# A change to a kernel

A Trainium2 kernel in raw Bass. Each change is traced through the code before it is run; then its result is given, and at the end why.

## The inputs

From the reference program:

~~~python
D_MODEL = 1024
BATCH = 1
SEQ = 1024
DEPTH = 2
N_MIX = 2
N_RWKV = (DEPTH + 1) // 2
N_ATTN = DEPTH // 2
N_VRES = max(N_RWKV - 1, 0)
RWKV_HEAD = 64
RWKV_HEADS = D_MODEL // RWKV_HEAD
DECAY_LORA = 64
ICLR_LORA = 64
VRES_LORA = 32
GATE_LORA = 128
GN_EPS = 64e-5
HEAD_DIM = 64
N_Q_HEADS = D_MODEL // HEAD_DIM
N_KV_HEADS = 4
GROUP = N_Q_HEADS // N_KV_HEADS
QKV_DIM = (N_Q_HEADS + 2 * N_KV_HEADS) * HEAD_DIM
WINDOW = 128
BLOCK = 128
ROPE_THETA = 500000.0
ROPE_DIM = HEAD_DIM // 4
D_FF = ((8 * D_MODEL // 3 + 255) // 256) * 256
RMS_EPS = 1e-6
kernel_name = "hybrid_rwkv7_swa_sink_swiglu_sandwich"
_drawn_inputs = setup_inputs
def setup_inputs(seed: int = 0) -> dict:
    key = jax.random.key(seed)
    ks = iter(jax.random.split(key, 40))
    D, H, N = D_MODEL, RWKV_HEADS, RWKV_HEAD
    nrm = lambda shape, scale: scale * jax.random.normal(next(ks), shape, jnp.float32)
    return {
        "x": nrm((BATCH, SEQ, D), 1.0),
        "norm_g": 1.0 + nrm((DEPTH, 4, D), 0.05),
        "rwkv_x_mix": jax.random.uniform(next(ks), (N_RWKV, 6, D), jnp.float32),
        "rwkv_w_rkv": nrm((N_RWKV, 3, D, D), D ** -0.5),
        "rwkv_w0": jax.random.uniform(next(ks), (N_RWKV, D), jnp.float32, -6.5, -1.5),
        "rwkv_w1": nrm((N_RWKV, D, DECAY_LORA), D ** -0.5),
        "rwkv_w2": nrm((N_RWKV, DECAY_LORA, D), 0.1 * DECAY_LORA ** -0.5),
        "rwkv_a0": nrm((N_RWKV, D), 0.1),
        "rwkv_a1": nrm((N_RWKV, D, ICLR_LORA), D ** -0.5),
        "rwkv_a2": nrm((N_RWKV, ICLR_LORA, D), 0.5 * ICLR_LORA ** -0.5),
        "rwkv_v0": 1.0 + nrm((N_VRES, D), 0.1),
        "rwkv_v1": nrm((N_VRES, D, VRES_LORA), D ** -0.5),
        "rwkv_v2": nrm((N_VRES, VRES_LORA, D), 0.5 * VRES_LORA ** -0.5),
        "rwkv_g1": nrm((N_RWKV, D, GATE_LORA), D ** -0.5),
        "rwkv_g2": nrm((N_RWKV, GATE_LORA, D), GATE_LORA ** -0.5),
        "rwkv_k_k": 0.85 + nrm((N_RWKV, D), 0.05),
        "rwkv_k_a": 1.0 + nrm((N_RWKV, D), 0.05),
        "rwkv_r_k": -0.04 + nrm((N_RWKV, H, N), 0.05),
        "rwkv_lnx_w": 1.0 + nrm((N_RWKV, D), 0.05),
        "rwkv_lnx_b": nrm((N_RWKV, D), 0.02),
        "rwkv_w_o": nrm((N_RWKV, D, D), D ** -0.5),
        "attn_w_qkv": nrm((N_ATTN, D, QKV_DIM), D ** -0.5),
        "attn_b_qkv": nrm((N_ATTN, QKV_DIM), 0.02),
        "attn_sinks": nrm((N_ATTN, N_Q_HEADS), 1.0),
        "attn_w_o": nrm((N_ATTN, N_Q_HEADS * HEAD_DIM, D), (N_Q_HEADS * HEAD_DIM) ** -0.5),
        "attn_b_o": nrm((N_ATTN, D), 0.02),
        "ffn_w_gate_up": nrm((DEPTH, D, 2 * D_FF), D ** -0.5),
        "ffn_w_down": nrm((DEPTH, D_FF, D), D_FF ** -0.5),
    }
def setup_inputs(seed=0):
    import zlib
    import numpy as np
    out = dict(_drawn_inputs(seed))
    spreads = {}
    factors = {'rwkv_w1': 8.0, 'rwkv_w2': 8.0, 'attn_sinks': 6.84}
    for name, (base, spread) in spreads.items():
        noise = np.random.default_rng([zlib.crc32(name.encode()), seed]).standard_normal(out[name].shape)
        drawn = base * np.exp(spread * noise) if base else spread * noise
        out[name] = __import__('jax').numpy.asarray(drawn.astype(out[name].dtype))
    for name, factor in factors.items():
        out[name] = (out[name] * factor).astype(out[name].dtype)
    return out
~~~

## The kernel

This version passes the check below. Parts that the changes do not touch are left out, as marked.

~~~python
from contextlib import ExitStack
import numpy as np
import concourse.bass as bass
from concourse import mybir
F32 = mybir.dt.float32
F32R = mybir.dt.float32r
ALU = mybir.AluOpType
ACT = mybir.ActivationFunctionType
AX_X = mybir.AxisListType.X
LN_EXP = "natural_log_exp_and_others"
P = 128
D = 1024
T = 1024
KT = D // P
HALF = 512
D_FF = 2816
FG = D_FF // (2 * P)
HD = 64
C = 64
NHP = D // P
# ... lines 21 to 26 left out
LN_SHIFT = 17
N_RKV, N_LORA, N_WO = 0, 24, 27
N_F0 = N_WO + 8
N_QKV = N_F0 + 6 * FG
# ... lines 31 to 36 stand in the diff
def shape_constants():
    i = np.arange(P)
    same = lambda n: (i[:, None] // n) == (i[None, :] // n)
    up = i[None, :] > i[:, None]
# ... lines 41 to 53 left out
    for h in (0, HD):
        for d in range(rope // 2):
            lo, hi = h + d, h + d + rope // 2
# ... lines 57 to 65 left out
    m0 = np.where(band & (kj >= P), 0, far).astype(np.float32)
    at = np.concatenate([cos, sin, perm, m0, m], 1).astype(np.float32)
    return base, rw, at
def build_program(nc, xT, wt, par, lora2, cbase, crw, cat, out):
    ctx = ExitStack()
    with ctx:
        def keep(stack, name, shape, dt=F32):
            return stack.enter_context(nc.sbuf_tensor(name, shape, dt))
        def sem(name):
            return ctx.enter_context(nc.semaphore(name))
        xh = keep(ctx, "xh", [P, KT, T], F32R)
        xl = keep(ctx, "xl", [P, KT, T], F32R)
# ... lines 78 to 80 left out
        sqb = keep(ctx, "sqb", [P, 2, T])
        tmp = keep(ctx, "tmp", [P, 2, T])
        cb = keep(ctx, "cb", [P, 3 * P])
        pr = keep(ctx, "pr", [P, NPAR])
        ident, ones, blk = (cb[:, i * P:(i + 1) * P] for i in range(3))
        rstd = keep(ctx, "rstd", [P, T])
        ps = ctx.enter_context(nc.psum_tensor("ps", [P, 4, T], F32))
# ... lines 88 to 94 left out
        lor = keep(s_ab, "lor", [P, 3, T])
        s_a = ExitStack()
        h = keep(s_a, "h", [P, KT, T + 1])
        xx = keep(s_a, "xx", [P, KT, T])
        ost = keep(s_a, "ost", [P, 2, T])
# ... lines 100 to 140 left out
        T0, T1, T2, T3 = (sqb[:, i // 2, (i % 2) * HALF:(i % 2) * HALF + HALF] for i in range(4))
        T4, T5, T6, T7 = (tmp[:, i // 2, (i % 2) * HALF:(i % 2) * HALF + HALF] for i in range(4))
        rkv_d = nc.dram_tensor("rkv_scratch", [3, NHP, P, T], F32).ap()
        x_d = nc.dram_tensor("x_scratch", [P, KT, T], F32).ap()
        c_in, a_in = sem("const_loaded"), sem("phase_const_loaded")
# ... lines 146 to 152 stand in the diff
        h_ready, xx_ready = sem("h_ready"), sem("shift_diff_ready")
        o_full, o_dma = [sem("spill0_full"), sem("spill1_full")], [sem("spill0_written"), sem("spill1_written")]
        lo_ready = sem("lora_ready")
        res_done = sem("residual_done")
        sg_ready, up_mul, hid_hi, hid_ready = (sem(n) for n in ("silu_ready", "hidden_ready", "hidden_hi_ready", "hidden_split"))
        dn_full, dn_evac, y_zero = sem("down_full"), sem("down_added"), sem("y_zeroed")
        st_full = [sem(f"st{i}_full") for i in range(14)]
        st_evac = [sem(f"st{i}_evac") for i in range(14)]
        dt_ready, x1_ready = sem("Dt_ready"), sem("X1_ready")
        e_ready = sem("E_ready")
        rhs_full, rhs_sbr, sa_full, sa_sbr, ds_full, s_ready = (sem(n) for n in (
            "rhs_full", "rhs_copied", "sa_full", "sa_copied", "chunk_done", "state_ready"))
        l_in, lg_in, r_in, k_in = sem("l2_loaded"), sem("l2g_loaded"), sem("r_loaded"), sem("k_loaded")
        v_in = [sem("v_loaded0"), sem("v_loaded1")]
        zw_f, za_f, mean_f, ss_f, var_f, g_f, bon_f = (sem(n + "_full") for n in ("zw", "za", "mean", "ss", "var", "g", "bonus"))
        zw_e, za_e, mean_e, ss_e, var_e, g_e, bon_e = (sem(n + "_read") for n in ("zw", "za", "mean", "ss", "var", "g", "bonus"))
        ksq_r, s_r, sm_r, P_r, ssm_r, rinv_r, prep_done, rk_r, sp_ready = (sem(n) for n in (
            "key_square", "decay_sum", "decay_sum_prev", "decays", "ss_clamped", "key_rnorm", "prep_done", "rk_ready", "state_decayed"))
        y_sb, yc_r, ysq_r, yrs_r, z_r, zhi_r, z_ready = (sem(n) for n in (
            "y_copied", "y_centred", "y_square", "y_rstd", "z_ready", "z_hi", "z_split"))
        pq_r = sem("post_params")
        y_tile, pp_r = sem("y_tile_done"), sem("prep_params")
        raw_r, rot_f, rot_r = sem("qkv_raw"), sem("rotated_full"), sem("rope_done")
        vtr_f, vtr_r, kd_r, pad_r = sem("v_transposed"), sem("v_tokens"), sem("keys_ready"), sem("kv_padded")
        s_f, sm_m, nm_r, p_r, p_n, pt_f, pt_r, o_f, o_r = (sem(n) for n in (
            "scores_full", "scores_masked", "max_ready", "probs_ready", "probs_normed",
            "pT_full", "pT_copied", "o_full", "o_hi"))
        oz_r, den_r = sem("o_split"), sem("denominators_ready")
        st_out = sem("out_written")
        class Own:
            def __init__(self, eng, s):
                self.eng, self.s, self.n, self.r = eng, s, 0, 0
            def link(self, ins):
                self.n += 1
                ins.then_inc(self.s, 1)
                self.eng.wait_ge(self.s, self.r + self.n)
        def bank(b):
            return ps[:, b // 2, (b % 2) * HALF:(b % 2) * HALF + HALF]
        def halves():
            return [(0, HALF), (HALF, T)]
        def inv_bank(s, g):
            return (2 * s + g) % 3
        def prior(s, g):
            e = 2 * s + g
            if e >= 3:
# ... lines 198 to 203 stand in the diff
        def _(sp):
            sp.dma_start(cb[:], cbase).then_inc(c_in, 16)
            sp.dma_start(pr[:], par).then_inc(c_in, 16)
            sp.dma_start(wst[:, 0, :], wt[0]).then_inc(w_dma[0], 16)
            sp.dma_start(wst[:, 1, :], wt[1]).then_inc(w_dma[1], 16)
            with sp.Fori(0, (N_ALL - 3) // 2) as i:
                for u in range(2):
                    sp.wait_ge(w_split, 2 * i + u + 1)
# ... lines 212 to 230 stand in the diff
            def load_piece(hp, pc, first):
                r = 2 * hp + pc
                if not first:
                    pool.wait_ge(prep_done, r)
# ... lines 235 to 243 left out
                pool.dma_start(rin[:], rkv_d[0, hp][:, cols]).then_inc(r_in, 16)
                pool.dma_start(kin[:], rkv_d[1, hp][:, cols]).then_inc(k_in, 16)
                pool.dma_start(vin[:, pc, :], rkv_d[2, hp][:, cols]).then_inc(v_in[pc], 16)
# ... lines 247 to 250 left out
            def merge_masks(k, a, nopr):
                for g in range(2):
# ... lines 253 to 255 left out
                    for lv in range(3):
                        ins = pool.tensor_tensor(Et[g][:, lv], Sm[a][g][:, :, 0, :],
# ... lines 258 to 273 left out
            with pool.Fori(1, NHP - 1) as hp:
                body(hp, False, False)
            body(NHP - 1, False, True)
            pool.wait_ge(z_ready, 16)
# ... lines 278 to 289 stand in the diff
            pool.memset(kd[:, :, 0:P], 0.0)
            pool.memset(vt[:, 0, :, :], 0.0).then_inc(pad_r, 1)
            for it in range(NB * NKV):
                pool.wait_ge(den_r, it + 1)
                for i in range(4):
                    p_i = sc[:, it % 3, i * 2 * P:(i + 1) * 2 * P]
                    ins = pool.tensor_scalar(p_i, p_i, st[:, it % 3, 5, i:i + 1], None, ALU.mult)
# ... lines 297 to 323 stand in the diff
                    for lo, hi in halves():
                        ins = pe.matmul(ps[:, 3, lo:hi], ones, sqb[:, kt % 2, lo:hi],
                                        start=(kt == 0), stop=(kt == KT - 1))
                    ins.then_inc(sq_used, 1)
            stats(0)
            def rkv(j, t, r):
# ... lines 330 to 336 stand in the diff
                with pe.Fori(0, 2) as i:
                    for t in range(4):
                        rkv(j, t, i)
# ... lines 340 to 346 stand in the diff
                b = bank(inv_bank(s, g))
                ps_, pg, back = prior(s, g)
                if not (back and nopr):
                    pe.wait_ge(st_evac[ps_], 2 * (k - back) + pg + 1)
                cols = slice(a * 256 + g * P, a * 256 + g * P + P)
                if s < 2:
                    hh = slice(HD * s, HD * s + HD)
                    for i, L in enumerate((Bt, Kt)):
# ... lines 355 to 453 left out
            def post(e, p, hp, pc, alone):
# ... lines 455 to 467 left out
                else:
# ... lines 469 to 472 left out
                    mm(bank(B_AUX1), l2g[:], lor[:, 2, cols], True).then_inc(g_f, 1)
# ... lines 474 to 510 left out
            pe.wait_ge(lo_ready, 3)
# ... lines 512 to 516 left out
            with pe.Fori(1, NHP - 1) as hp:
# ... lines 518 to 520 left out
                post(e, 15, NHP - 1, 1, 2)
            def project(n0, m0):
                for t in range(8):
# ... lines 524 to 537 stand in the diff
                                                start=(kt == 0 and j == 0), stop=(kt == KT - 1 and j == 2))
                    ins.then_inc(w_used, 1)
                def down(G, n, ws, cc, buf, gated):
                    pe.wait_ge(w_split, n + 1)
                    for m in range(4):
                        if cc == 0 and gated:
                            pe.wait_ge(sg_ready if m % 2 == 0 else up_mul, 2 * (G + 1) + m // 2 + 1)
                        else:
                            pe.wait_ge(dn_evac, 8 * G + 4 * cc + m - 3)
                        for kk in range(2):
                            pe.wait_ge(hid_ready, 2 * G + kk + 1)
# ... lines 549 to 553 left out
                        ins.then_inc(dn_full, 1)
                G = FG * L
                for t in range(4):
                    gate_up(n0 + t, (s0 + t) % 2, t)
                for t in range(4):
                    pe.wait_ge(sg_ready if t % 2 == 0 else up_mul, 2 * G + t // 2 + 1)
# ... lines 560 to 562 left out
                def group(g, n, buf):
                    for t in range(4):
                        pe.wait_ge(dn_evac, 8 * (g - 2) + 4 + t + 1)
                        gate_up(n + t, (s0 + t) % 2, t)
                    down(g - 1, n + 4, s0, 0, 1 - buf, True)
                    down(g - 1, n + 5, 1 - s0, 1, 1 - buf, True)
                with pe.Fori(0, (FG - 3) // 2) as i:
                    for v in range(2):
                        group(2 * i + G + 2 + v, 12 * i + n0 + 10 + 6 * v, v)
                group(G + FG - 1, n0 + 4 + 6 * (FG - 2), 0)
# ... lines 573 to 580 stand in the diff
                n = N_QKV + l
                dense(n, 0, l % 2, None, 7 * KT)
            def turn(l):
                sl = 2 + l % 2
                pe.wait_ge(mm_evac, 8 + l + 1)
# ... lines 586 to 639 left out
                if it >= 1:
                    values(it - 1)
                probs(it)
# ... lines 643 to 652 stand in the diff
            def w_round(n, r, after):
                act.wait_ge(w_dma[n % 2], 8 * r + 16 * (n // 2 + 1))
# ... lines 655 to 702 stand in the diff
                b = bank(inv_bank(s, g))
                act.wait_ge(st_full[s], 2 * k + g + 1)
                if s == 2:
                    if not (type(k) is int and k < 2):
# ... lines 707 to 716 left out
                act.activation(dst, b[:, 0:n], ACT.Copy).then_inc(st_evac[s], 1)
            def scan(f, hp, u, first):
# ... lines 719 to 723 left out
                if ph == 0:
                    act.wait_ge(rhs_full, n + 1)
                    act.activation(rhs_sb[tp, :], b[tp, 0:P], ACT.Copy).then_inc(rhs_sbr, 1)
                elif ph == 1:
# ... lines 728 to 730 left out
                    act.activation(SA[g][tp, :], b[tp, P:2 * P], ACT.Copy).then_inc(sa_sbr, 1)
            def prep(e, r, hp, pc):
                if e == 0:
# ... lines 734 to 739 left out
                    act.activation(T0, bank(B_AUX0), ACT.Sigmoid, bias=pcp[:, 0:1]).then_inc(zw_e, 1)
                    act.wait_ge(za_f, r + 1)
                    act.activation(T5, bank(B_AUX1), ACT.Sigmoid, bias=pcp[:, 1:2]).then_inc(za_e, 1)
                    act.preload_act_table_set(LN_EXP)
                    act.wait_ge(k_in, 16 * (r + 1))
                    act.activation(T6, kin[:], ACT.Square, scale=pcp[:, 2:3]).then_inc(ksq_r, 1)
# ... lines 746 to 751 left out
                else:
                    act.wait_ge(ss_e, r + 1)
                    own.link(act.activation(T6, T6, ACT.Ln, scale=float(2 ** LN_SHIFT)))
                    act.activation(T6, T6, ACT.Exp, scale=-0.5, bias=pr[:, KSH:KSH + 1]).then_inc(rinv_r, 1)
            def post(e, p, hp, pc):
                if e == 0:
                    act.wait_ge(y_tile, 4 * (p + 1))
                    act.activation(ysb[:], bank(B_Y), ACT.Copy).then_inc(y_sb, 1)
                elif e == 1:
                    act.wait_ge(yc_r, p + 1)
                    act.activation(psq, ysb[:], ACT.Square).then_inc(ysq_r, 1)
# ... lines 763 to 766 left out
                else:
                    act.wait_ge(z_r, p + 1)
                    act.activation(xh[:, hp, pc * HALF:(pc + 1) * HALF], zt, ACT.Copy).then_inc(zhi_r, 1)
# ... lines 770 to 802 left out
            n, per = own.n, 4
            with act.Fori(1, NHP - 1) as hp:
                own.r = per * hp - per
                body(hp, False, False)
            assert own.n == n + per
            own.n, own.r = n + per * (NHP - 2), 0
# ... lines 809 to 815 stand in the diff
                    if bias is None:
                        ins = act.activation(y[:, t, :], ps[:, t % 4, :], ACT.Copy)
# ... lines 818 to 828 stand in the diff
                def silu(g, i, count):
                    act.wait_ge(w_used, count)
                    if not (type(g) is int and g == 0):
                        act.wait_ge(up_mul, 2 * g + i - 1)
                    act.activation(sqb[:, i, :], ps[:, 2 * i, :], ACT.Silu).then_inc(sg_ready, 1)
                def hidden(g, i, buf):
                    act.wait_ge(up_mul, 2 * g + i + 1)
                    act.activation(hidh[:, buf, i, :], tmp[:, i, :], ACT.Copy).then_inc(hid_hi, 1)
                G = FG * L
# ... lines 838 to 845 left out
                def group(g, n, r, u, prev, buf):
# ... lines 847 to 855 left out
                    w_round(n + 6, r, (dn_full, 8 * (g - 1) + 4))
                group(G + 1, n0 + 4, 0, used + 4, (w_used, used + 4), 1)
                with act.Fori(0, (FG - 3) // 2) as i:
                    for v in range(2):
                        g = 2 * i + G + 2 + v
                        group(g, n0 + 10 + 6 * v, 12 * i, 8 * i + used + 8 + 4 * v, (dn_full, 8 * (g - 2) + 8), v)
# ... lines 862 to 875 stand in the diff
                act.wait_ge(w_used, U0 + l + 1)
                if l >= 2:
                    act.wait_ge(rot_r, l - 1)
                act.activation(tmp[:, l % 2, :], ps[:, l % 2, :], ACT.Identity,
                               bias=pr[:, BQKV + l:BQKV + l + 1]).then_inc(mm_evac, 1)
            def v_out(l):
                act.wait_ge(rot_f, l + 1)
                kv = 2 * (l - 10)
                act.activation(vt[:, 1:NB + 1, kv:kv + 2, :].rearrange("p n a b -> p n (a b)"),
                               ps[:, 2 + l % 2, :].rearrange("p (n c) -> p n c", c=P), ACT.Copy).then_inc(rot_r, 1)
# ... lines 886 to 895 left out
            def soft(it):
# ... lines 897 to 899 left out
                for i in range(4):
                    ins = act.activation(sc[:, b, i * 2 * P:(i + 1) * 2 * P], sc[:, b, i * 2 * P:(i + 1) * 2 * P], ACT.Exp,
                                         bias=st[:, b, 1, i:i + 1], accum_out=st[:, b, 2, i:i + 1])
                ins.then_inc(p_r, 1)
            def turned(it):
# ... lines 905 to 907 left out
                act.activation(pT[:].rearrange("p a b -> p (a b)"), ps[:, 2, :], ACT.Copy).then_inc(pt_r, 1)
            def o_hi(it):
                n, kv = it // NKV, it % NKV
                act.wait_ge(o_f, it + 1)
                act.activation(xh[:, 2 * kv:2 * kv + 2, n * P:(n + 1) * P],
                               bank(6 + it % 2)[:, 0:2 * P].rearrange("p (a b) -> p a b", b=P), ACT.Copy).then_inc(o_r, 1)
# ... lines 914 to 917 left out
            for it in range(IT):
                if it >= 1:
                    o_hi(it - 1)
                turned(it)
                if it + 2 < IT:
# ... lines 923 to 937 stand in the diff
            stt = dve.scalar_tensor_tensor
# ... lines 939 to 993 stand in the diff
                if s < 2:
                    dve.wait_ge(st_full[s], 2 * k + g + 1)
                    if s == 0 and not (type(k) is int and k < 2):
                        dve.wait_ge(y_tile, 2 * k - 3 + g)
                    dve.tensor_tensor(Sm[a][g][:, s].rearrange("p (i j) c -> p i (j c)", i=2),
                                      b.rearrange("p (i c) -> p i c", i=2),
                                      m_si.unsqueeze(1).to_broadcast([P, 2, 2 * P]), ALU.mult).then_inc(st_evac[s], 1)
                    if s == 1:
                        dve.wait_ge(st_evac[0], 2 * k + g + 1)
                        dve.wait_ge(st_evac[1], 2 * k + g + 1)
                        dve.tensor_tensor(Dt[g][:], Sm[a][g][:, :, 0, :], mu8.unsqueeze(1).to_broadcast([P, 2, P]),
                                          ALU.mult).then_inc(dt_ready, 1)
                        dve.wait_ge(dt_ready, 2 * k + g + 1)
                        dve.tensor_tensor(TT[a][g][:, 0], Dt[g][:], ident.unsqueeze(1).to_broadcast([P, 2, P]),
                                          ALU.add).then_inc(x1_ready, 1)
# ... lines 1009 to 1012 left out
                elif s in (6, 13):
                    dve.wait_ge(st_full[s], 2 * k + g + 1)
                    dve.tensor_tensor(tt0, tt0, b[:, 0:2 * P], ALU.add).then_inc(st_evac[s], 1)
                elif s in (9, 11):
                    dve.wait_ge(st_full[s], 2 * k + g + 1)
                    tt = TT[a][g][:].rearrange("p a b c -> p (a b c)")
                    dve.tensor_tensor(tt, tt, b, ALU.add).then_inc(st_evac[s], 1)
            def scan(f, hp, u, first):
# ... lines 1021 to 1024 left out
                if ph == 0:
# ... lines 1026 to 1033 left out
                    dve.tensor_scalar(SP[:], S[:], pe_col, None, ALU.mult).then_inc(sp_ready, 1)
# ... lines 1035 to 1043 left out
            def prep(e, r, hp, pc, after):
                if e == 0:
                    if pc == 0:
                        src = pr[:, W0:W0 + 40].rearrange("p (v h) -> p v h", h=NHP)[:, :, hp:hp + 1] if type(hp) is int else \
                            pr[:, W0:W0 + 40].rearrange("p (v h) -> p v h", h=NHP)[:, :, bass.ds(hp, 1)]
                        own.link(dve.tensor_copy(pcp[:, 0:5].unsqueeze(2), src))
                        dve.tensor_scalar(pcp[:, 5:6], pcp[:, 3:4], -1.0, 1.0, ALU.mult, ALU.add).then_inc(pp_r, 1)
# ... lines 1051 to 1079 left out
            def post(e, p, hp, pc):
                if e == 0:
                    if pc == 0:
                        src = pr[:, LNW:LNW + 16].rearrange("p (v h) -> p v h", h=NHP)
                        src = src[:, :, hp:hp + 1] if type(hp) is int else src[:, :, bass.ds(hp, 1)]
# ... lines 1085 to 1087 left out
                elif e == 1:
# ... lines 1089 to 1093 left out
                    dve.tensor_tensor(zt, zt, bank(B_AUX1), ALU.mult).then_inc(z_r, 1)
                else:
                    dve.wait_ge(zhi_r, p + 1)
                    cols = slice(pc * HALF, pc * HALF + HALF)
                    dve.tensor_tensor(xl[:, hp, cols], zt, xh[:, hp, cols].bitcast(F32), ALU.subtract).then_inc(z_ready, 1)
# ... lines 1099 to 1125 left out
            dve.wait_ge(lo_ready, 3)
# ... lines 1127 to 1139 left out
            with dve.Fori(1, NHP - 1) as hp:
                own.r = per * hp - per
                body(hp, False, False)
            assert own.n == n + per, own.n - n
            own.n, own.r = n + per * (NHP - 2), 0
            body(NHP - 1, False, True)
            for e in range(3):
# ... lines 1147 to 1155 stand in the diff
                def hidden(g, i):
                    dve.wait_ge(sg_ready, 2 * g + i + 1)
                    dve.wait_ge(w_used, used(g, i))
                    dve.tensor_tensor(tmp[:, i, :], sqb[:, i, :], ps[:, 2 * i + 1, :], ALU.mult).then_inc(up_mul, 1)
                def hidden_lo(g, i, buf):
                    dve.wait_ge(hid_hi, 2 * g + i + 1)
                    dve.tensor_tensor(hidl[:, buf, i, :], tmp[:, i, :], hidh[:, buf, i, :].bitcast(F32),
                                      ALU.subtract).then_inc(hid_ready, 1)
                def used(g, i):
                    return (N_F0 if L == 0 else N_F0 + 4 * FG + 20) + 4 * (g - G) + 2 * i + 2
                def add(g, m):
                    dve.wait_ge(dn_full, 8 * g + m + 1)
                    dve.tensor_tensor(y[:, m, :], y[:, m, :], ps[:, m % 4, :], ALU.add).then_inc(dn_evac, 1)
# ... lines 1169 to 1175 left out
                dve.wait_ge(y_zero, L + 1)
                def group(g, n, buf):
# ... lines 1178 to 1185 left out
                    for m in range(4):
                        add(g - 1, m)
                    w_lo(n + 6, s0)
                    for m in range(4, 8):
                        add(g - 1, m)
                group(G + 1, n0 + 4, 1)
                with dve.Fori(0, (FG - 3) // 2) as i:
                    for v in range(2):
# ... lines 1194 to 1209 stand in the diff
                dve.wait_ge(rot_f, l + 1)
                own.link(dve.tensor_tensor(b, rot, sinT, ALU.mult))
                own.link(dve.tensor_tensor(raw, raw, cosT, ALU.mult))
                if l < 8:
                    own.link(dve.tensor_tensor(raw, raw, b, ALU.add))
                    dve.tensor_scalar(q[:, l, :], raw, SCALE, None, ALU.mult).then_inc(rot_r, 1)
                else:
                    kv = 2 * (l - 8)
                    dve.tensor_tensor(kd[0:HD, kv, P:], raw[0:HD, :], b[0:HD, :], ALU.add).then_inc(kd_r, 1)
                    dve.tensor_tensor(kd[HD:P, kv + 1, P:], raw[HD:P, :], b[HD:P, :], ALU.add).then_inc(rot_r, 1)
# ... lines 1220 to 1225 left out
            def masked(it):
# ... lines 1227 to 1232 left out
                dve.tensor_tensor(s3, ps[:, it % 2, :].rearrange("p (i c) -> p i c", c=2 * P),
                                  msk[min(n, 1)].unsqueeze(1).to_broadcast([P, 4, 2 * P]), ALU.add).then_inc(sm_m, 1)
# ... lines 1235 to 1239 left out
                dve.tensor_tensor(st[:, b, 3, :], st[:, b, 1, :], sk, ALU.add).then_inc(nm_r, 1)
# ... lines 1241 to 1245 left out
            def o_lo(it):
# ... lines 1247 to 1249 left out
                dve.tensor_tensor(xl[:, 2 * kv:2 * kv + 2, dst], bank(6 + it % 2)[:, 0:2 * P].rearrange("p (a b) -> p a b", b=P),
                                  xh[:, 2 * kv:2 * kv + 2, dst].bitcast(F32), ALU.subtract).then_inc(oz_r, 1)
# ... lines 1252 to 1258 left out
                if it + 2 < IT:
                    masked(it + 2)
                if it >= 1:
                    o_lo(it - 1)
# ... lines 1263 to 1273 stand in the diff
        k, n = w.shape
        return w.reshape(k // P, P, n // P, P).transpose(2, 1, 0, 3).reshape(n // P, P, -1)
    def wide(w):
        return np.concatenate([w, np.zeros((w.shape[0], P - w.shape[1]), w.dtype)], 1)
    def ffn(L):
        gu, dn = tiles(f["ffn_w_gate_up"][L]), f["ffn_w_down"][L]
        dn = dn.reshape(FG, 2, P, 2, HALF).transpose(0, 3, 2, 1, 4).reshape(FG, 2, P, T)
# ... lines 1281 to 1306 left out
    xT = f["x"][0].T.reshape(KT, P, T).transpose(1, 0, 2)
# ... lines 1308 to 1321 left out
~~~

## The check

Each version is built for the chip and then run in the instruction-level simulator with its race detector on. The run must end, and the outputs must be finite and agree with the reference within bounds. A version can fail by a data race, a semaphore race, a deadlock, NaN or inf, wrong values, a read of memory that it has not written, or a refusal by the build. The simulator fills memory that was never written with NaN and refuses most reads of bytes that still belong to an earlier tile.

## Change 1, to the kernel above

~~~diff
--- before.py
+++ after.py
@@ -31,6 +31,7 @@
 N_AO = N_QKV + 12
 N_F1 = N_AO + 8
 N_ALL = N_F1 + 6 * FG
+MIX_LAST = (7, 15, 23, 24, 25)
 G0, MIX, W0, A0, KK, KA, RK, LNW, LNB = 0, 64, 112, 120, 128, 136, 144, 152, 160
 BQKV, BO, SINK, EPS_RMS, EPS_GN, KSH = 168, 180, 188, 204, 205, 206
 NPAR = 207
@@ -146,7 +147,11 @@
         w_dma = [sem("w_loaded0"), sem("w_loaded1")]
         w_hi, w_split, w_used = sem("w_hi_ready"), sem("w_split_ready"), sem("w_tile_used")
         mm_evac = sem("tile_evacuated")
+        x_first = [sem(f"x_part{i}_loaded") for i in range(4)]
         x_in, x_out = sem("x_loaded"), sem("x_saved")
+        x_odd, x_used, xx_odd = sem("x_odd_split_ready"), sem("x_tile_used"), sem("shift_diff_odd_ready")
+        acc_sq, acc_done, sum_full = sem("y_square_ready"), sem("y_squares_added"), sem("y_sum_full")
+        scaled, res_odd = sem("y_scaled"), sem("residual_odd_done")
         sq_ready, sq_used, rs_ready = sem("square_ready"), sem("square_used"), sem("rstd_ready")
         xn_ready, xhi_ready, x_ready = sem("normed_ready"), sem("x_hi_ready"), sem("x_split_ready")
         act_own, dve_own, pool_own = sem("scalar_step"), sem("vector_step"), sem("pool_step")
@@ -198,6 +203,10 @@
                 return (e - 3) // 2, (e - 3) % 2, 0
             e = {0: 27, 1: 25, 2: 26}[e]
             return e // 2, e % 2, 1
+        def xs(kt):
+            return (tmp if kt % 4 < 2 else sqb)[:, kt % 2, :]
+        def wait_x(eng, n):
+            eng.wait_ge(x_odd if n % 2 else x_ready, n // 2 + 1)
         B_SC, B_Y, B_AUX0, B_AUX1 = 3, 4, 5, 6
         block = ctx.enter_context(nc.Block())
         @block.sync
@@ -212,19 +221,34 @@
                     sp.dma_start(wst[:, u, :], wt[2 * i + 2 + u]).then_inc(w_dma[u], 16)
             sp.wait_ge(w_split, N_ALL - 2)
             sp.dma_start(wst[:, 0, :], wt[N_ALL - 1]).then_inc(w_dma[0], 16)
+            for kt in range(KT):
+                sp.wait_ge(res_odd if kt % 2 else res_done, KT // 2 * 3 + kt // 2 + 1)
+                sp.dma_start(out[:, kt, :], x[:, kt, :]).then_inc(st_out, 16)
+            sp.wait_ge(st_out, 16 * KT)
         @block.gpsimd
         def _(pool):
             own = Own(pool, pool_own)
-            pool.dma_start(h[:, :, 1:T + 1], xT).then_inc(x_in, 16)
+            for i in range(4):
+                pool.dma_start(h[:, 2 * i:2 * i + 2, 1:T + 1], xT[:, 2 * i:2 * i + 2, :]).then_inc(x_first[i], 16)
             own.link(pool.memset(h[:, :, 0:1], 0.0))
-            for kt in range(KT):
+            def lo_odd(b):
+                for kt in range(1, KT, 2):
+                    pool.wait_ge(xhi_ready, b + kt + 1)
+                    pool.tensor_tensor(xl[:, kt, :], xs(kt), xh[:, kt, :].bitcast(F32), ALU.subtract).then_inc(x_odd, 1)
+            for kt in range(1, KT, 2):
                 pool.wait_ge(h_ready, kt + 1)
-                pool.tensor_tensor(xx[:, kt, :], h[:, kt, 0:T], h[:, kt, 1:T + 1], ALU.subtract).then_inc(xx_ready, 1)
-            with pool.Fori(0, 12) as i:
-                for u in range(2):
-                    pool.wait_ge(o_full[u], i + 1)
-                    pool.dma_start(rkv_d.rearrange("a b p t -> (a b) p t")[2 * i + u], ost[:, u, :]).then_inc(o_dma[u], 16)
-            pool.wait_ge(x_ready, 6 * KT)
+                pool.tensor_tensor(xx[:, kt, :], h[:, kt, 0:T], h[:, kt, 1:T + 1], ALU.subtract).then_inc(xx_odd, 1)
+            lo_odd(0)
+            for j in range(3):
+                with pool.Fori(0, 4) as i:
+                    for u in range(2):
+                        pool.wait_ge(o_full[u], i + 4 * j + 1)
+                        pool.dma_start(rkv_d[j][2 * i + u], ost[:, u, :]).then_inc(o_dma[u], 16)
+                lo_odd(KT * (j + 1))
+            for j in (4, 5):
+                lo_odd(KT * j)
+            wait_x(pool, 6 * KT - 2)
+            wait_x(pool, 6 * KT - 1)
             pool.wait_ge(o_dma[0], 16 * 12)
             pool.wait_ge(o_dma[1], 16 * 12)
             pool.dma_start(cr[:], crw).then_inc(a_in, 16)
@@ -278,12 +302,23 @@
             pool.wait_ge(ds_full, 16 * NHP)
             pool.wait_ge(e_ready, 2 * 32)
             pool.dma_start(x[:], xT).then_inc(x_in, 16)
-            def ffn_zero(L):
-                pool.wait_ge(res_done, KT * (2 * L + 1))
+            def residual_odd(i):
+                for kt in range(1, KT, 2):
+                    pool.wait_ge(scaled, KT * i + kt + (1 if kt == KT - 1 else 2))
+                    pool.tensor_tensor(x[:, kt, :], x[:, kt, :], y[:, kt, :], ALU.add).then_inc(res_odd, 1)
+            def ffn_zero(i):
+                pool.wait_ge(res_done, KT // 2 * (i + 1))
+                pool.wait_ge(res_odd, KT // 2 * (i + 1))
                 pool.memset(y[:], 0.0).then_inc(y_zero, 1)
+            pool.wait_ge(x_in, 16)
+            residual_odd(0)
+            lo_odd(6 * KT)
             ffn_zero(0)
-            pool.wait_ge(res_done, KT * 2)
+            residual_odd(1)
+            pool.wait_ge(res_done, KT // 2 * 2)
+            pool.wait_ge(res_odd, KT // 2 * 2)
             pool.dma_start(x_d, x[:]).then_inc(x_out, 16)
+            lo_odd(7 * KT)
             pool.wait_ge(x_out, 16)
             pool.wait_ge(xn_ready, KT * 2)
             pool.dma_start(ca[:], cat).then_inc(a_in, 16)
@@ -297,27 +332,34 @@
                 ins.then_inc(p_n, 1)
             pool.wait_ge(oz_r, NB * NKV)
             pool.dma_start(x[:], x_d).then_inc(x_in, 16)
-            ffn_zero(1)
-            for kt in range(KT):
-                pool.wait_ge(res_done, KT * 3 + kt + 1)
-                pool.dma_start(out[:, kt, :], x[:, kt, :]).then_inc(st_out, 16)
-            pool.wait_ge(st_out, 16 * KT)
+            pool.wait_ge(x_in, 32)
+            residual_odd(2)
+            lo_odd(8 * KT)
+            ffn_zero(2)
+            residual_odd(3)
         @block.tensor
         def _(pe):
             pe.wait_ge(c_in, 32)
-            def dense(n, r, slot, free, xb):
+            def dense(n, r, slot, free, xb, count_x=False):
                 pe.wait_ge(w_split, n + r + 1)
                 if free is not None:
                     pe.wait_ge(mm_evac, free + r)
                 for kt in range(KT):
                     if xb is not None:
-                        pe.wait_ge(x_ready, xb + kt + 1)
+                        wait_x(pe, xb + kt)
                     for j, (a, b) in enumerate(((wh, xh), (wh, xl), (wl, xh))):
                         for lo, hi in halves():
                             ins = pe.matmul(ps[:, slot, lo:hi], a[:, n % 2, kt * P:(kt + 1) * P],
                                             b[:, kt, lo:hi], start=(kt == 0 and j == 0),
                                             stop=(kt == KT - 1 and j == 2))
+                    if count_x and kt < KT - 1:
+                        ins.then_inc(x_used, 1)
                 ins.then_inc(w_used, 1)
+            def stats_y(i):
+                pe.wait_ge(acc_done, (KT - 1) * (i + 1))
+                for lo, hi in halves():
+                    ins = pe.matmul(ps[:, 3, lo:hi], ones, rstd[:, lo:hi], start=True, stop=True)
+                ins.then_inc(sum_full, 1)
             def stats(nn):
                 for kt in range(KT):
                     pe.wait_ge(sq_ready, KT * nn + kt + 1)
@@ -330,7 +372,7 @@
                 n = 8 * j + t
                 if n >= 4:
                     pe.wait_ge(o_full[t % 2], (n - 4) // 2 + 1 + 2 * r)
-                dense(n, 4 * r, t % 4, None, KT * j)
+                dense(n, 4 * r, t % 4, None, KT * j, True)
             for t in range(8):
                 rkv(0, t, 0)
             for j in (1, 2):
@@ -340,7 +382,7 @@
             for j in range(3):
                 n = N_LORA + j
                 pe.wait_ge(o_full[n % 2], (n - 4) // 2 + 1)
-                dense(n, 0, n % 4, None, KT * (3 + j))
+                dense(n, 0, n % 4, None, KT * (3 + j), True)
             def mm(o, a, b, start, stop=True):
                 return pe.matmul(o, a, b, start=start, stop=stop, skip_group_check=True)
             def stage(s, g, k, a, nopr):
@@ -524,14 +566,14 @@
                     dense(n0 + t, 0, t % 4, m0 + t - 3 if t >= 4 else None, None)
             pe.wait_ge(z_ready, 16)
             project(N_WO, 0)
+            stats_y(0)
             stats(1)
-            stats(2)
             def ffn(L, n0, xb):
                 s0 = n0 % 2
                 def gate_up(n, ws, t):
                     pe.wait_ge(w_split, n + 1)
                     for kt in range(KT):
-                        pe.wait_ge(x_ready, xb + kt + 1)
+                        wait_x(pe, xb + kt)
                         for j, (a, b) in enumerate(((wh, xh), (wh, xl), (wl, xh))):
                             for lo, hi in halves():
                                 ins = pe.matmul(ps[:, t, lo:hi], a[:, ws, kt * P:(kt + 1) * P], b[:, kt, lo:hi],
@@ -573,8 +615,8 @@
                 down(G + FG - 1, n0 + 6 * FG - 2, s0, 0, 0, False)
                 down(G + FG - 1, n0 + 6 * FG - 1, 1 - s0, 1, 0, False)
             ffn(0, N_F0, 6 * KT)
-            stats(3)
-            stats(4)
+            stats_y(1)
+            stats(2)
             def qkv(l):
                 if l >= 2:
                     pe.wait_ge(mm_evac, 8 + l - 1)
@@ -643,10 +685,10 @@
             values(IT - 1)
             pe.wait_ge(oz_r, IT)
             project(N_AO, 20)
-            stats(5)
-            stats(6)
+            stats_y(2)
+            stats(3)
             ffn(1, N_F1, 8 * KT)
-            stats(7)
+            stats_y(3)
         @block.scalar
         def _(act):
             own = Own(act, act_own)
@@ -655,48 +697,50 @@
                 if after:
                     act.wait_ge(*after)
                 act.activation(wh[:, n % 2, :], wst[:, n % 2, :], ACT.Copy).then_inc(w_hi, 1)
-            def squares(nn, src, ready):
+            def squares(nn, src):
                 for kt in range(KT):
-                    if ready:
-                        act.wait_ge(ready[0], ready[1] + (kt + 1 if ready[2] else 0))
+                    if nn == 0:
+                        act.wait_ge(x_first[kt // 2], 16)
+                    else:
+                        act.wait_ge(res_odd if kt % 2 else res_done, KT // 2 * (nn - 1) + kt // 2 + 1)
                     if KT * nn + kt >= 2:
                         act.wait_ge(sq_used, KT * nn + kt - 1)
                     act.activation(sqb[:, kt % 2, :], src(kt), ACT.Square).then_inc(sq_ready, 1)
-            def root(nn, after):
+            def square_y(i, t, ready):
+                act.wait_ge(*ready)
+                if t >= 3:
+                    act.wait_ge(acc_done, (KT - 1) * i + t - 2)
+                act.activation(sqb[:, t % 2, :] if t else rstd[:], y[:, t, :], ACT.Square).then_inc(acc_sq, 1)
+            def root(summed, after):
                 act.preload_act_table_set(LN_EXP)
-                act.wait_ge(sq_used, KT * nn + KT)
+                act.wait_ge(*summed)
                 if after:
                     act.wait_ge(*after)
                 own.link(act.activation(rstd[:], ps[:, 3, :], ACT.Ln, bias=pr[:, EPS_RMS:EPS_RMS + 1], scale=1.0 / D))
                 act.activation(rstd[:], rstd[:], ACT.Exp, scale=-0.5).then_inc(rs_ready, 1)
-            def x_round(b):
+            def x_round(b, used=None):
                 for kt in range(KT):
                     act.wait_ge(xn_ready, b + kt + 1)
-                    act.activation(xh[:, kt, :], tmp[:, kt % 2, :], ACT.Copy).then_inc(xhi_ready, 1)
+                    if used is not None:
+                        act.wait_ge(*((x_used, (KT - 1) * (used - 1) + kt + 1) if kt < KT - 1 else (w_used, used)))
+                    act.activation(xh[:, kt, :], xs(kt), ACT.Copy).then_inc(xhi_ready, 1)
             act.wait_ge(c_in, 32)
             w_round(0, 0, None)
-            squares(0, lambda kt: h[:, kt, 1:T + 1], (x_in, 16, False))
-            root(0, None)
-            def spill(n, r):
-                w_round(n + 1, 4 * r, (w_used, n + 4 * r) if n >= 1 else None)
-                act.wait_ge(w_used, n + 4 * r + 1)
-                if n >= 2:
-                    act.wait_ge(o_dma[n % 2], 32 * r + 16 * (n // 2))
-                act.activation(ost[:, n % 2, :], ps[:, n % 4, :], ACT.Copy).then_inc(o_full[n % 2], 1)
+            squares(0, lambda kt: h[:, kt, 1:T + 1])
+            root((sq_used, KT), None)
             x_round(0)
-            for t in range(8):
-                spill(t, 0)
-            for j in (1, 2):
-                x_round(KT * j)
-                with act.Fori(0, 2) as i:
-                    for t in range(4):
-                        spill(8 * j + t, i)
-            for j, f in enumerate((ACT.Tanh, ACT.Copy, ACT.Sigmoid)):
-                n = N_LORA + j
-                x_round(KT * (3 + j))
-                w_round(n + 1, 0, (w_used, n))
+            for n in range(N_LORA + 3):
+                w_round(n + 1, 0, (w_used, n) if n >= 1 else None)
+                if n in MIX_LAST:
+                    x_round(KT * (MIX_LAST.index(n) + 1), n + 1)
                 act.wait_ge(w_used, n + 1)
-                act.activation(lor[:, j, :], ps[:, n % 4, :], f).then_inc(lo_ready, 1)
+                if n < N_LORA:
+                    if n >= 2:
+                        act.wait_ge(o_dma[n % 2], 16 * (n // 2))
+                    act.activation(ost[:, n % 2, :], ps[:, n % 4, :], ACT.Copy).then_inc(o_full[n % 2], 1)
+                else:
+                    f = (ACT.Tanh, ACT.Copy, ACT.Sigmoid)[n - N_LORA]
+                    act.activation(lor[:, n - N_LORA, :], ps[:, n % 4, :], f).then_inc(lo_ready, 1)
             def evac(s, g, k, a):
                 if s not in (2, 3, 4, 7, 8, 10, 12):
                     return
@@ -809,7 +853,7 @@
             body(NHP - 1, False, True)
             for e in range(4):
                 post(e, 15, NHP - 1, 1)
-            def project(n0, m0, used, bias):
+            def project(i, n0, m0, used, bias):
                 for t in range(8):
                     w_round(n0 + t + 1, 0, (w_used, used + t))
                     act.wait_ge(w_used, used + t + 1)
@@ -818,11 +862,11 @@
                     else:
                         ins = act.activation(y[:, t, :], ps[:, t % 4, :], ACT.Identity, bias=pr[:, bias + t:bias + t + 1])
                     ins.then_inc(mm_evac, 1)
-            project(N_WO, 0, N_WO, None)
-            squares(1, lambda kt: y[:, kt, :], (mm_evac, 0, True))
-            root(1, None)
-            squares(2, lambda kt: x[:, kt, :], (res_done, 0, True))
-            root(2, (res_done, KT))
+                    square_y(i, t, (mm_evac, m0 + t + 1))
+            project(0, N_WO, 0, N_WO, None)
+            root((sum_full, 1), None)
+            squares(1, lambda kt: x[:, kt, :])
+            root((sq_used, 2 * KT), (scaled, KT))
             x_round(6 * KT)
             def ffn(L, n0, used):
                 s0 = n0 % 2
@@ -862,14 +906,15 @@
                 g = G + FG - 1
                 group(g, n0 + 4 + 6 * (FG - 2), 0, used + 4 * (FG - 1), (dn_full, 8 * (g - 2) + 8), 0)
                 w_round(n0 + 6 * FG - 1, 0, (dn_full, 8 * (g - 1) + 8))
-                if L == 0:
-                    w_round(n0 + 6 * FG, 0, (dn_full, 8 * g + 4))
+                for m in range(8):
+                    if m == 4 and L == 0:
+                        w_round(n0 + 6 * FG, 0, (dn_full, 8 * g + 4))
+                    square_y(2 * L + 1, m, (dn_evac, 8 * g + m + 1))
             U0 = N_F0 + 4 * FG
             ffn(0, N_F0, N_F0)
-            squares(3, lambda kt: y[:, kt, :], (dn_evac, 8 * FG, False))
-            root(3, (xn_ready, 7 * KT))
-            squares(4, lambda kt: x[:, kt, :], (res_done, KT, True))
-            root(4, (res_done, 2 * KT))
+            root((sum_full, 2), None)
+            squares(2, lambda kt: x[:, kt, :])
+            root((sq_used, 3 * KT), (scaled, 2 * KT))
             x_round(7 * KT)
             def heads_in(l):
                 w_round(N_QKV + l + 1, 0, (w_used, U0 + l) if l >= 1 else (dn_full, 8 * FG))
@@ -923,15 +968,13 @@
                     soft(it + 2)
             o_hi(IT - 1)
             act.wait_ge(oz_r, IT)
-            project(N_AO, 20, U0 + 12, BO)
-            squares(5, lambda kt: y[:, kt, :], (mm_evac, 20, True))
-            root(5, None)
-            squares(6, lambda kt: x[:, kt, :], (res_done, 2 * KT, True))
-            root(6, (res_done, 3 * KT))
+            project(2, N_AO, 20, U0 + 12, BO)
+            root((sum_full, 3), None)
+            squares(3, lambda kt: x[:, kt, :])
+            root((sq_used, 4 * KT), (scaled, 3 * KT))
             x_round(8 * KT)
             ffn(1, N_F1, U0 + 20)
-            squares(7, lambda kt: y[:, kt, :], (dn_evac, 16 * FG, False))
-            root(7, (xn_ready, 9 * KT))
+            root((sum_full, 4), None)
         @block.vector
         def _(dve):
             own = Own(dve, dve_own)
@@ -939,55 +982,64 @@
             def w_lo(n, ws):
                 dve.wait_ge(w_hi, n + 1)
                 dve.tensor_tensor(wl[:, ws, :], wst[:, ws, :], wh[:, ws, :].bitcast(F32), ALU.subtract).then_inc(w_split, 1)
-            def x_split(b, make, used):
+            def x_split(b, make):
                 def lo(kt):
                     dve.wait_ge(xhi_ready, b + kt + 1)
-                    dve.tensor_tensor(xl[:, kt, :], tmp[:, kt % 2, :], xh[:, kt, :].bitcast(F32), ALU.subtract).then_inc(x_ready, 1)
-                if used:
-                    dve.wait_ge(*used)
+                    dve.tensor_tensor(xl[:, kt, :], xs(kt), xh[:, kt, :].bitcast(F32), ALU.subtract).then_inc(x_ready, 1)
                 for kt in range(KT):
-                    if b + kt >= 2:
-                        dve.wait_ge(x_ready, b + kt - 1)
+                    if b + kt >= 4:
+                        wait_x(dve, b + kt - 4)
                     make(kt).then_inc(xn_ready, 1)
-                    if kt >= 1:
-                        lo(kt - 1)
-                lo(KT - 1)
+                    if kt >= 2 and kt % 2 == 0:
+                        lo(kt - 2)
+                lo(KT - 2)
             def g_col(c, kt):
                 return pr[:, c + kt:c + kt + 1]
             def normed(gc):
                 def make(kt):
-                    return stt(out=tmp[:, kt % 2, :], in0=x[:, kt, :], scalar=g_col(gc, kt), in1=rstd[:], op0=ALU.mult, op1=ALU.mult)
+                    return stt(out=xs(kt), in0=x[:, kt, :], scalar=g_col(gc, kt), in1=rstd[:], op0=ALU.mult, op1=ALU.mult)
                 return make
-            def residual(i, gc, nn, ready):
-                dve.wait_ge(rs_ready, nn + 1)
+            def add_square(i, t):
+                dve.wait_ge(acc_sq, KT * i + t + 1)
+                if t > 1:
+                    dve.wait_ge(acc_done, (KT - 1) * i + t - 1)
+                dve.tensor_tensor(rstd[:], rstd[:], sqb[:, t % 2, :], ALU.add).then_inc(acc_done, 1)
+            def residual(i, gc, ready):
+                dve.wait_ge(rs_ready, 2 * i + 2)
                 if ready:
                     dve.wait_ge(*ready)
-                for kt in range(KT):
-                    own.link(stt(out=y[:, kt, :], in0=y[:, kt, :], scalar=g_col(gc, kt), in1=rstd[:], op0=ALU.mult, op1=ALU.mult))
-                    dve.tensor_tensor(x[:, kt, :], x[:, kt, :], y[:, kt, :], ALU.add).then_inc(res_done, 1)
+                for j in range(KT // 2):
+                    for kt in (2 * j + 1, 2 * j):
+                        stt(out=y[:, kt, :], in0=y[:, kt, :], scalar=g_col(gc, kt), in1=rstd[:], op0=ALU.mult, op1=ALU.mult).then_inc(scaled, 1)
+                    dve.wait_ge(scaled, KT * i + 2 * j + 2)
+                    dve.tensor_tensor(x[:, 2 * j, :], x[:, 2 * j, :], y[:, 2 * j, :], ALU.add).then_inc(res_done, 1)
             w_lo(0, 0)
             dve.wait_ge(rs_ready, 1)
             dve.wait_ge(pool_own, 1)
-            for kt in range(KT):
+            def first_norm(kt):
                 stt(out=h[:, kt, 1:T + 1], in0=h[:, kt, 1:T + 1], scalar=g_col(G0, kt), in1=rstd[:],
                     op0=ALU.mult, op1=ALU.mult).then_inc(h_ready, 1)
+                if kt % 2 == 0:
+                    dve.wait_ge(h_ready, kt + 1)
+                    dve.tensor_tensor(xx[:, kt, :], h[:, kt, 0:T], h[:, kt, 1:T + 1], ALU.subtract).then_inc(xx_ready, 1)
             def mixed(j):
                 def make(kt):
-                    dve.wait_ge(xx_ready, kt + 1)
-                    return stt(out=tmp[:, kt % 2, :], in0=xx[:, kt, :], scalar=g_col(MIX + KT * j, kt), in1=h[:, kt, 1:T + 1],
+                    if j == 0 and kt + 2 < KT:
+                        first_norm(kt + 2)
+                    if j == 0:
+                        dve.wait_ge(xx_odd if kt % 2 else xx_ready, kt // 2 + 1)
+                        dve.wait_ge(h_ready, kt + 1)
+                    return stt(out=xs(kt), in0=xx[:, kt, :], scalar=g_col(MIX + KT * j, kt), in1=h[:, kt, 1:T + 1],
                                op0=ALU.mult, op1=ALU.add)
                 return make
-            x_split(0, mixed(0), None)
-            for t in range(8):
-                w_lo(t + 1, (t + 1) % 2)
-            for j in (1, 2):
-                x_split(KT * j, mixed(j), (w_used, 8 * j))
-                with dve.Fori(0, 2) as i:
-                    for t in range(4):
-                        w_lo(4 * i + 8 * j + t + 1, (t + 1) % 2)
-            for j in range(3):
-                x_split(KT * (3 + j), mixed(3 + j), (w_used, N_LORA + j))
-                w_lo(N_LORA + j + 1, (N_LORA + j + 1) % 2)
+            first_norm(0)
+            first_norm(1)
+            x_split(0, mixed(0))
+            for n in range(N_LORA + 3):
+                w_lo(n + 1, (n + 1) % 2)
+                if n in MIX_LAST:
+                    j = MIX_LAST.index(n) + 1
+                    x_split(KT * j, mixed(j))
             def evac(s, g, k, a):
                 b = bank(inv_bank(s, g))
                 tt0 = TT[a][g][:, 0].rearrange("p a b -> p (a b)")
@@ -1147,9 +1199,11 @@
                 post(e, 15, NHP - 1, 1)
             for t in range(8):
                 w_lo(N_WO + t + 1, (N_WO + t + 1) % 2)
-            residual(0, G0 + KT, 1, (x_in, 32))
+                if t >= 1:
+                    add_square(0, t)
+            residual(0, G0 + KT, (x_in, 16))
             dve.wait_ge(rs_ready, 3)
-            x_split(6 * KT, normed(G0 + 2 * KT), None)
+            x_split(6 * KT, normed(G0 + 2 * KT))
             def ffn(L, n0):
                 s0 = n0 % 2
                 G = FG * L
@@ -1194,16 +1248,17 @@
                         group(2 * i + G + 2 + v, 12 * i + n0 + 10 + 6 * v, v)
                 group(G + FG - 1, n0 + 4 + 6 * (FG - 2), 0)
                 w_lo(n0 + 6 * FG - 1, 1 - s0)
-                for m in range(4):
+                for m in range(8):
+                    if m == 4 and L == 0:
+                        w_lo(n0 + 6 * FG, s0)
                     add(G + FG - 1, m)
-                if L == 0:
-                    w_lo(n0 + 6 * FG, s0)
-                for m in range(4, 8):
-                    add(G + FG - 1, m)
+                    if m >= 2:
+                        add_square(2 * L + 1, m - 1)
+                add_square(2 * L + 1, 7)
             ffn(0, N_F0)
-            residual(1, G0 + 3 * KT, 3, None)
+            residual(1, G0 + 3 * KT, None)
             dve.wait_ge(rs_ready, 5)
-            x_split(7 * KT, normed(G0 + 4 * KT), None)
+            x_split(7 * KT, normed(G0 + 4 * KT))
             def rotate(l):
                 raw, rot, b = tmp[:, l % 2, :], ps[:, 2 + l % 2, :], sqb[:, l % 2, :]
                 dve.wait_ge(mm_evac, 8 + l + 1)
@@ -1263,11 +1318,13 @@
             o_lo(IT - 1)
             for t in range(8):
                 w_lo(N_AO + t + 1, (N_AO + t + 1) % 2)
-            residual(2, G0 + 5 * KT, 5, (x_in, 48))
+                if t >= 1:
+                    add_square(2, t)
+            residual(2, G0 + 5 * KT, (x_in, 32))
             dve.wait_ge(rs_ready, 7)
-            x_split(8 * KT, normed(G0 + 6 * KT), None)
+            x_split(8 * KT, normed(G0 + 6 * KT))
             ffn(1, N_F1)
-            residual(3, G0 + 7 * KT, 7, None)
+            residual(3, G0 + 7 * KT, None)
 def lay_out(i):
     f = {k: np.asarray(v) for k, v in i.items()}
     def tiles(w):
~~~

### Trace

1. The diff in order, facts only.
- Constants: `MIX_LAST = (7, 15, 23, 24, 25)`.
- Semaphores: `x_first[0..3]`, `x_odd`, `x_used`, `xx_odd`, `acc_sq`, `acc_done`, `sum_full`, `scaled`, `res_odd`.
- Helpers: `xs(kt)` gives four staging slots, tmp0, tmp1, sqb0, sqb1; `wait_x` picks `x_odd` or `x_ready` by parity.
- Sync: takes over the output stores, gated by `res_odd`/`res_done`.
- Pool: four-part `h` load, odd `xx`, odd `xl`, the `rkv_d` spills split by j, odd residual adds, `ffn_zero`.
- PE: `wait_x`, `count_x`, and `stats_y` (one ones-matmul per half over `rstd`, into `ps[:, 3]`).
- Act: `squares`, `square_y`, `root`, `x_round(b, used)`, and an unrolled n loop of 27 trips.
- DVE: `x_split`, `add_square`, `residual`, `first_norm`, `mixed`, and the unrolled loop.

2. `h` load and first statistics. Pool issues four DMAs, each adding 16 to its own `x_first[i]`. Act waits `x_first[kt // 2], 16` before squaring tile kt, so tiles 2i and 2i+1 match part i. Each semaphore has a single DMA in flight, so the full 16 means the data has landed, as the Trainium skill says of DMA completion. `root((sq_used, KT), None)` waits for 8, then adds to `rs_ready`. DVE waits `rs_ready, 1` and `pool_own, 1`. The column-0 memset and the loads are thus ordered before DVE touches `h`, and the squares held in sqb have been consumed before `xs(2)` reuses sqb. This closes.

3. The slot rule in `x_split(0, mixed(0))`. Before `make(kt)`, for `b + kt >= 4`, DVE runs `wait_x(dve, b + kt - 4)`. Tile kt reuses the slot of tile kt-4, and `lo` of that tile is its last reader. Tile 4 waits `x_ready >= 1`; tile 5 waits `x_odd >= 1`; tile 6 waits `x_ready >= 2`; tile 7 waits `x_odd >= 2`. As a guard against overwriting, the rule is right. Whether each wait can be met depends on Pool's order.

4. DVE, first trips. `first_norm(0)` gives `h_ready` = 1, waits for it, and writes `xx[0]` (`xx_ready` = 1). `first_norm(1)` gives `h_ready` = 2.
- make(0): calls `first_norm(2)`, `h_ready` = 3, `xx_ready` = 2; writes tmp0, `xn_ready` = 1.
- make(1): `first_norm(3)`, `h_ready` = 4; waits `xx_odd >= 1`. Pool's kt=1 trip needs `h_ready >= 2`, which is met. `xn_ready` = 2.
- make(2): `first_norm(4)`, `h_ready` = 5; `xn_ready` = 3; then `lo(0)` waits `xhi_ready >= 1`, supplied by Act's `x_round(0)`; `x_ready` = 1.
- make(3): `first_norm(5)`, `h_ready` = 6; waits `xx_odd >= 2`. Pool's kt=3 trip needs `h_ready >= 4`, which is met. `xn_ready` = 4.
- kt=4: `wait_x(dve, 0)` needs `x_ready >= 1`, met. make(4): `first_norm(6)`, `h_ready` = 7; `xn_ready` = 5. `lo(2)` gives `x_ready` = 2 after `xhi_ready >= 3`.

5. DVE at kt=5. The loop runs the wait before `make(kt)`:
`if b + kt >= 4: wait_x(dve, b + kt - 4)` becomes `wait_x(dve, 1)`, which is `x_odd >= 1//2 + 1` = 1. Only after that does `make(5)` call `first_norm(7)`, the eighth increment of `h_ready`. Can Pool raise `x_odd` to 1 with `h_ready` at 7?

6. Pool at the same time. Its program is `for kt in range(1, KT, 2): pool.wait_ge(h_ready, kt + 1)` with the `xx` subtraction, then `lo_odd(0)`. Trips 1, 3 and 5 need `h_ready` 2, 4 and 6, all reached. Trip 7 needs `h_ready >= 8`. The count stands at 7, because `first_norm(7)` sits inside `make(5)`. `lo_odd(0)`, the first source of `x_odd`, comes after this trip in Pool's program. Pool waits for DVE's eighth `h_ready`, and DVE waits for Pool's first `x_odd`.

7. Could another increment break the circle? `h_ready` is raised only in `first_norm`, on DVE. `x_odd` is raised only in `lo_odd`, on Pool. Act's `x_round(0)` needs `xn_ready >= 6` for tile 5 and stops after five tiles. PE's dense 0 waits at tile 1 through `wait_x(pe, 1)` on `x_odd`. None of the four can proceed, so the cycle is closed on every schedule.

8. The next round, in case the first cycle were absent. Act at n = 7 runs `x_round(8, 8)` before its spill, and that spill is the fourth increment of `o_full[1]`. Pool's j=0 loop at i=3, u=1 waits `o_full[1] >= 4` before `lo_odd(8)`. DVE in `x_split(8, ...)` at kt=5 waits `wait_x(dve, 9)`, so `x_odd >= 5`, while `lo_odd(0)` supplies only 4. `xn_ready` would stop at 13 and Act's tile 5 needs 14. This is a second, independent cycle: Act waits on DVE, DVE on Pool, Pool on Act.

9. `x_used`, briefly. Every dense n from 0 to 26 adds 7, for kt 0 to 6, after its three products. `(KT - 1) * (used - 1) + kt + 1` with used = 8, kt = 0 is 50, the first tile of dense 7, which is the last reader of the old mix. Tile 7 uses `w_used >= 8`. `xl` is written after `xhi_ready`, which follows the same wait. The counts are consistent.

10. Squares of `y`. `square_y` at t=0 writes `rstd`; t=1 and t=2 fill sqb1 and sqb0; t=3 waits `acc_done >= 7i + 1`, which is the add that read t=1. `stats_y` waits for `7(i + 1)`. This closes.

11. Residual. DVE issues scaling in the order 1, 0, 3, 2, 5, 4, 7, 6. Pool waits `8i + kt + 2` for kt 1, 3 and 5, and `8i + 8` for kt 7. Tile 1 is the first increment but waits for 3, so every count covers its tile. The output stores wait for 12 + kt//2 + 1 of the matching parity, which closes. All of this lies after the blocked point.

12. Weighing. The first cycle is met near the start, during mix 0, before any dense group completes. It involves only printed lines, holds for any timing, and leaves nothing racing or unwritten before it. The second cycle would stop the kernel later in the same way. The forecast is a deadlock: DVE held at `x_odd >= 1` before tile 5, Pool held at `h_ready >= 8`, and PE and Act starved behind them.

Verdict before the run: it deadlocks (chance of passing: 2 in 100).

### Result

The version deadlocked.

~~~text
DeadlockException: Deadlock detected!
simulate(): machine quiescent with 51 timeline(s) still parked — deadlock:
  core 0 I-10556: parked on SemWait { wait: SyncWait { sync_type: semaphore, id: 125, ant_name: Some("normed_ready"), wait_mode: sem_ge_imm, wait_value: Some(6), wait_reg: None }, receive_overhead_ns: 8 }
  core 0 I-117: parked on SemWait { wait: SyncWait { sync_type: semaphore, id: 131, ant_name: Some("h_ready"), wait_mode: sem_ge_imm, wait_value: Some(8), wait_reg: None }, receive_overhead_ns: 35 }
[cut]
~~~

## Trying a fix

Steps 5 to 8 found both cycles. `h_ready >= 8` is Pool's trip 7, and `normed_ready >= 6` is Act's tile 5; the rest of the message is cut. A repair must issue `first_norm(7)` before `wait_x(dve, 1)`, and each `lo_odd(KT * (j + 1))` before the spill of n = 8j + 7.

~~~diff
--- before.py
+++ after.py
@@ -240,10 +240,14 @@
                 pool.tensor_tensor(xx[:, kt, :], h[:, kt, 0:T], h[:, kt, 1:T + 1], ALU.subtract).then_inc(xx_odd, 1)
             lo_odd(0)
+            def spill_out(j, i, u):
+                pool.wait_ge(o_full[u], i + 4 * j + 1)
+                pool.dma_start(rkv_d[j][2 * i + u], ost[:, u, :]).then_inc(o_dma[u], 16)
             for j in range(3):
-                with pool.Fori(0, 4) as i:
+                with pool.Fori(0, 3) as i:
                     for u in range(2):
-                        pool.wait_ge(o_full[u], i + 4 * j + 1)
-                        pool.dma_start(rkv_d[j][2 * i + u], ost[:, u, :]).then_inc(o_dma[u], 16)
+                        spill_out(j, i, u)
+                spill_out(j, 3, 0)
                 lo_odd(KT * (j + 1))
+                spill_out(j, 3, 1)
             for j in (4, 5):
                 lo_odd(KT * j)
@@ -1025,6 +1029,6 @@
             def mixed(j):
                 def make(kt):
-                    if j == 0 and kt + 2 < KT:
-                        first_norm(kt + 2)
+                    if j == 0 and kt + 3 < KT:
+                        first_norm(kt + 3)
                     if j == 0:
                         dve.wait_ge(xx_odd if kt % 2 else xx_ready, kt // 2 + 1)
@@ -1035,4 +1039,5 @@
             first_norm(0)
             first_norm(1)
+            first_norm(2)
             x_split(0, mixed(0))
             for n in range(N_LORA + 3):
~~~

`make(4)` now issues `first_norm(7)`, so Pool's trip 7 ends and `lo_odd(0)` feeds `x_odd`. Before each `lo_odd(KT * (j + 1))` Pool needs only spills up to n = 8j + 6, which Act issues before its `x_round`. The last spill then follows, and Act first needs its `o_dma[1]` count at n = 8j + 9. Every spill still occurs once, in order per slot. The later residual counts also close; the remaining risk is a hidden race in left-out lines. Chance of passing: 83 in 100.

The patched version passed the check.

The pass bears out the two reorderings together; neither hunk was tested alone, and the patched version was not run on a chip. The patch cures both cycles, but the spill of n = 8j + 7 now starts after four odd `xl` tiles.

"A repair must issue" is too strong: interleaving `lo_odd(0)` with Pool's `xx` trips also breaks the first cycle, and placing Act's spill before `x_round` the second. "at n = 8j + 9" fails for j = 2, since `if n < N_LORA` keeps n = 25 from waiting on `o_dma[1]`.

## Why change 1 failed

The deciding rule comes from the code: each engine stops in its own program at an unmet wait, so an increment placed behind that wait cannot help to meet it. Before the change DVE issued all eight first-norm instructions ahead of `x_split`, made every `xl` tile itself, and Act spilled a round's last tile before the next `x_round`; the split's only wait on Pool was for the `xx` tiles, and the `h_ready` counts these needed came from instructions that DVE had issued earlier. A chip would hang as well, since the Trainium skill's page on debugging hangs names an unsatisfiable set of semaphore waits as a cause of hangs (not run).

The trace in hindsight. The forecast of a deadlock was right, and steps 4 to 7 decided it. The second circle of step 8 recounts correctly. No run showed it by itself: the failing run stopped earlier, and the patched version reorders its lines together with those of the first. The residual counts of step 11 hold on a recount. The failing run never reached them, nor the waits of step 9, nor what step 10 describes; the patched version ran through all of these lines unchanged and passed.

To carry over. When work is split between engines and one of them waits on another inside a slot-reuse loop, write out every program involved to the first reuse wait and check that its supplier does not sit behind a count that can rise only after that wait has passed, whether the waiting engine raises it or a third engine that depends on it. Repeat this for the next round, where a spill trigger may come after the same work.
